# A change to a kernel

A Trainium2 kernel in raw Bass. Each change is traced through the code before it is run; then its result is given, and at the end why.

## The inputs

From the reference program:

~~~python
D_MODEL = 1024
BATCH = 1
SEQ = 512
DEPTH = 1
D_MIX = D_MODEL
D_HGRN = D_MIX // 2
HGRN_HEAD_DIM = 128
HGRN_HEADS = D_HGRN // HGRN_HEAD_DIM
HGRN_CHUNK = 64
D_ATTN = D_MIX - D_HGRN
ATTN_HEAD_DIM = 64
ATTN_HEADS = D_ATTN // ATTN_HEAD_DIM
DILATED_PATTERNS = ((128, 1), (512, 4), (2048, 16))
D_IN_PROJ = 4 * D_HGRN + 3 * D_ATTN
N_EXPERTS = 32
TOP_K = 4
D_EXPERT = D_MODEL
SWIGLU_ALPHA = 1.702
SWIGLU_LIMIT = 7.0
MOE_BLOCK = 128
NORM_EPS = 1e-6
kernel_name = 'hymba_hgrn2_dilated_moe_block'
_drawn_inputs = setup_inputs
def setup_inputs(seed: int = 0) -> dict:
    key = jax.random.key(seed)
    ks = jax.random.split(key, 16)
    f32 = jnp.float32
    nrm = lambda k, shape, scale: jax.random.normal(k, shape, f32) * scale
    return {
        'x': jax.random.normal(ks[0], (BATCH, SEQ, D_MODEL), f32),
        'norm1_g': 1.0 + nrm(ks[1], (DEPTH, D_MODEL), 0.02),
        'w_in': nrm(ks[2], (DEPTH, D_MODEL, D_IN_PROJ), D_MODEL ** -0.5),
        'hgrn_lb_logits': nrm(ks[3], (DEPTH + 1, D_HGRN), 0.5),
        'hgrn_norm_g': 1.0 + nrm(ks[4], (DEPTH, D_HGRN), 0.02),
        'attn_norm_g': 1.0 + nrm(ks[5], (DEPTH, D_ATTN), 0.02),
        'w_out': nrm(ks[6], (DEPTH, D_MIX, D_MODEL), D_MIX ** -0.5),
        'norm2_g': 1.0 + nrm(ks[7], (DEPTH, D_MODEL), 0.02),
        'router_w': nrm(ks[8], (DEPTH, D_MODEL, N_EXPERTS), D_MODEL ** -0.5),
        'router_b': nrm(ks[9], (DEPTH, N_EXPERTS), 0.01),
        'w_up': nrm(ks[10], (DEPTH, N_EXPERTS, D_MODEL, 2 * D_EXPERT), D_MODEL ** -0.5),
        'b_up': nrm(ks[11], (DEPTH, N_EXPERTS, 2 * D_EXPERT), 0.01),
        'w_down': nrm(ks[12], (DEPTH, N_EXPERTS, D_EXPERT, D_MODEL), D_EXPERT ** -0.5),
        'b_down': nrm(ks[13], (DEPTH, N_EXPERTS, D_MODEL), 0.01),
        'final_norm_g': 1.0 + nrm(ks[14], (D_MODEL,), 0.02),
    }
def setup_inputs(seed=0):
    import zlib
    import numpy as np
    out = dict(_drawn_inputs(seed))
    spreads = {}
    factors = {'hgrn_norm_g': 3.163, 'b_up': 8.0, 'b_down': 8.0, 'final_norm_g': 2.872}
    for name, (base, spread) in spreads.items():
        noise = np.random.default_rng([zlib.crc32(name.encode()), seed]).standard_normal(out[name].shape)
        drawn = base * np.exp(spread * noise) if base else spread * noise
        out[name] = __import__('jax').numpy.asarray(drawn.astype(out[name].dtype))
    for name, factor in factors.items():
        out[name] = (out[name] * factor).astype(out[name].dtype)
    return out
~~~

## The kernel

This version passes the check below. Parts that the changes do not touch are left out, as marked.

~~~python
import math
from contextlib import ExitStack
import numpy as np
import concourse.bass as bass
from concourse import mybir
F32 = mybir.dt.float32
F32R = mybir.dt.float32r
BF16 = mybir.dt.bfloat16
I32 = mybir.dt.int32
ALU = mybir.AluOpType
ACT = mybir.ActivationFunctionType
AX = mybir.AxisListType
P = 128
SEQ = 512
TT = SEQ // P
D = 1024
# ... lines 17 to 22 left out
NCH = SEQ // CH
NE = 32
TOPK = 4
# ... lines 26 to 39 left out
STEP = P // 4
BIG, LESS = 3, 2
BLK = BIG * STEP
BIAS_ROWS = 3 * NE
PEELED = 28
AFTER = PEELED
# ... lines 46 to 51 stand in the diff
    cols = {}
    cols["ident"] = (p == f) * 1.0
    cols["ones"] = np.ones((P, P))
    cols["before"] = (p < f) * 1.0
    cols["iota"] = np.broadcast_to(f, (P, P)) * 1.0
    blocks = []
    for delta in range(TT - 1, -1, -1):
        d = P * delta + p - f
        count = np.zeros((P, P))
        for window, dil in PATTERNS:
            count += (d >= 0) & (d % dil == 0) & (d // dil <= window // dil)
        blocks.append(np.where(count > 0, np.log(np.maximum(count, 1)) * DH ** 0.5, NEG))
    cols["pairs"] = np.concatenate(blocks, 1)
    cols["chunk_causal"] = ((p // CH == f // CH) & (p <= f)) * 1.0
    cols["chunk_go"] = np.broadcast_to((np.arange(SEQ) % CH != 0)[None, :], (P, SEQ)) * 1.0
# ... lines 67 to 77 stand in the diff
        at += a.shape[1]
    return np.concatenate(list(cols.values()), 1).astype(np.float32), where
def hybrid_moe_block(nc, x, norm1_g, w_in, lb_logits, hgrn_g, attn_g, w_out, norm2_g, router_w,
                     router_b, w_up, b_up, w_down, b_down, final_g, consts, out, where):
    x = x[0]
# ... lines 83 to 85 left out
    acc_dram = nc.dram_tensor("expert_rows", (SEQ + P, D), F32, kind="Internal").ap()
    normed_dram = nc.dram_tensor("normed_rows", (SEQ + P, D), F32, kind="Internal").ap()
    ctx = ExitStack()
    with ctx:
        sems = {}
        def S(name):
            if name not in sems:
                sems[name] = ctx.enter_context(nc.semaphore(name))
            return sems[name]
        top = [16512]
        def at(name, shape, dt=F32):
            size = int(np.prod(shape[1:])) * (2 if dt is BF16 else 4)
# ... lines 98 to 104 stand in the diff
            a, b = where[name]
            return C[:, a:b]
        ident, ones = cst("ident"), cst("ones")
        bias_up = at("bias_up_parts", [BIAS_ROWS, NF], BF16)
        bias_down = at("bias_down_parts", [BIAS_ROWS, D], BF16)
        pos_t = at("pos_t", [P, TT, NE + 2])
        vals_t = at("vals_t", [P, TT, NE + 2, 2])
        row_t = at("row_t", [P, NE + 2], I32)
        row_f = at("row_f", [P, NE + 2])
        row_s = at("row_twice", [P, NE + 2])
        gate_t = at("gate_t", [P, BIG, NE + 2])
        block_off = at("block_off", [P, MAXX])
        small = at("small", [P, 336])
        CNT = at("counts_i", [P, 2 * MAXX + 8], I32)
        rb_rows = at("rb_rows", [P, NE])
        shared = top[0]
        def over(name, shape, offset, dt=F32):
            return nc.alloc_sbuf_tensor_at(name, shape, dt, offset=offset)
        X = at("x_rows", [P, TT, D])
        ht0 = top[0]
        HT = at("h_T", [P, DK, SEQ])
# ... lines 126 to 128 left out
        F = at("f_T", [P, HH, SEQ])
        K = at("k_T", [P, HH, SEQ])
        Q = at("q_T", [P, HH, SEQ])
        g0 = top[0]
        G = at("gate_T", [P, HH, SEQ])
        v0 = top[0]
        V = at("v_rows", [P, TT, HALF])
        AQ = at("aq_T", [P, 4, SEQ])
        AK = at("ak_T", [P, 4, SEQ])
# ... lines 138 to 142 left out
        QE = at("q_mid", [P, 2, SEQ])
        KE = at("k_mid", [P, 2, SEQ])
        QB = at("q_start", [P, 2, SEQ])
        KD = at("k_end", [P, 2, SEQ])
        B = at("log_decay", [P, SEQ])
        DD = at("decay_to_mid", [P, SEQ])
        DE = at("decay_to_end", [P, SEQ])
# ... lines 150 to 155 left out
        HX = over("h_high", [P, DK, SEQ], ht0, F32R)
        HL = over("h_low", [P, DK, SEQ], shared, F32R)
# ... lines 158 to 169 left out
        assert fk0 + 20480 + 1024 <= g0
# ... lines 171 to 175 left out
        OTH = over("attn_T_high", [P, 4, SEQ], fk0 + 8192, F32R)
        OTL = over("attn_T_low", [P, 4, SEQ], fk0, F32R)
        bias_raw = over("bias_raw", [BIAS_ROWS, NF], hg0 + 30720)
        bias_down_raw = over("bias_down_raw", [BIAS_ROWS, D], hg0 + 4096)
        LG = over("router_work", [P, 8, TT * NE], oa0)
        assert v0 + 32768 <= oa0 and oa0 + 8192 <= hg0
        assert top[0] <= hg0 + 49152
# ... lines 183 to 185 left out
        assert fk0 + 24576 == g0 and g0 + 8192 == v0
        xg0 = v0 + 16384
        XG = over("gathered", [P, D], xg0)
        xs = over("x_slots", [P, DK, BLK], xg0 + 4096)
        LN = over("lin", [P, BIG * 256], xg0 + 7168)
        GL = over("glu", [P, BIG, 256], xg0 + 7168)
        SG = over("sig", [P, BIG * 256], xg0 + 10240)
        As = over("a_slots", [P, BIG, 2 * DNC, STEP], xg0 + 13312)
        As_last = over("a_slots_last", [P, LESS, 2 * DNC, STEP], xg0 + 4096)
        SELT_last = over("token_sel_last", [P, SEQ], xg0, F32R)
        YP = over("y_parts", [P, 2, D], oa0, F32R)
        Y = over("y_rows", [P, D], oa0 + 4096)
        top[0] = hg0 + 49152
        sel0 = top[0]
        SEL = at("slot_sel", [P, TT, P])
        SEL1 = at("slot_sel_next", [P, TT, P])
        BSU = at("bias_sel_up", [BIAS_ROWS, STEP], BF16)
        BSD = at("bias_sel_down", [BIAS_ROWS, STEP], BF16)
        ID = at("expert_ids", [P, NE + 2], I32)
        ES = at("bias_row_at", [P, NE + 1])
# ... lines 206 to 219 stand in the diff
        items = over("item_work", [P, MAXX, NE], sel0)
        itw = over("block_work", [P, 2 * TT, NE], oa0 + 8192)
        XF = over("expert_sums", [P, TT, D], pair_at[OVER_PAIR])
        GF = over("final_g_rows", [P, D], pair_at[OVER_PAIR + 2])
        YF = over("final_out", [P, TT, D], pair_at[OVER_PAIR + 1])
        PS = ctx.enter_context(nc.psum_tensor("psum", [P, 8, 512], F32))
# ... lines 226 to 302 left out
        U = PS[:, 0:BIG, :]
        Yp = PS[:, 4:6, :]
        T = PS[:, 6:8, :].rearrange("p b (k m) -> p (b k) m", m=P)
        Tflat = PS[:, 6:8, :].rearrange("p b f -> p (b f)")
        Uflat = PS[:, 0:BIG, :].rearrange("p b (m f t two) -> p (b m) t f two", m=2, t=4, two=2)
        Yflat = PS[:, 4:6, :].rearrange("p b f -> p (b f)")
        Yp2 = Yflat.rearrange("p (g f) -> p g f", f=256)
        Yp_last = Tflat.rearrange("p (g f) -> p g f", f=256)
        raw_landed = [S(f"raw_landed{s}") for s in range(RAW // 2)]
        chunk_used = S("chunk_used")
        t_full, t_free = S("t_full"), S("t_free")
        sel_ready, idxg_ready = S("sel_ready"), S("idxg_ready")
        slot_ready, turns_ready = S("slot_ready"), S("turns_ready")
        gathered, acc_added, idxs_ready, y_ready = S("gathered"), S("acc_added"), S("idxs_ready"), S("y_ready")
# ... lines 317 to 347 left out
        assert OVER_PAIR * 2 >= NC * NE % RAW
        def groups(p):
            return BIG if p < 2 or (p % 2 == 1 and p < NE - 1) else LESS
        def nth(p):
            if groups(p) == BIG:
                return p if p < 2 else (p + 1) // 2
            return p - (NE - HALVES) if p >= NE - 2 else (p - 2) // 2
        class Place:
            def __init__(self, p):
                self.n, self.nth, self.expert = groups(p), nth(p), p
        HALVES = BIGS = NE // 2
# ... lines 359 to 368 left out
        def quarter(j):
            return slice(j * STEP, (j + 1) * STEP)
        block = ctx.enter_context(nc.Block())
        @block.sync
        def _(sp):
# ... lines 374 to 376 left out
            sp.dma_start(C[:, 0:2 * P], consts[:, 0:2 * P]).then_inc(S("c_in"), 16)
            sp.dma_start(vec_rows[0:8, :], norm1_g.rearrange("o (k p) -> (o k) p", p=P)).then_inc(S("vec_in"), 16)
            sp.dma_start(vec_rows[8:16, :], lb_logits.rearrange("r (k p) -> (r k) p", p=P)).then_inc(S("vec_in"), 16)
            sp.dma_start(vec_rows[16:20, :], hgrn_g.rearrange("o (k p) -> (o k) p", p=P)).then_inc(S("vec_in"), 16)
            sp.dma_start(vec_rows[20:24, :], attn_g.rearrange("o (k p) -> (o k) p", p=P)).then_inc(S("vec_in"), 16)
# ... lines 382 to 388 stand in the diff
                if 3 <= c < 3 + TT + 1:
                    sp.dma_start(acc_dram[(c - 3) * P:(c - 2) * P, :], ZR[:, :]).then_inc(S("zeros_out"), 16)
                if c == 6:
                    for n in range(3):
                        sp.dma_start(bias_raw[n * NE:(n + 1) * NE, :], b_up).then_inc(S("bias_in"), 16)
# ... lines 394 to 408 left out
            def load_pair(q, n, m, e):
# ... lines 410 to 412 left out
                if kind == "up":
                    src = w_up[bass.ds(e, 1), c * P:(c + 2) * P, :].rearrange("e (p t) n -> p (e t n)", t=2)
                else:
                    src = w_down[bass.ds(e, 1), 2 * c * P:2 * (c + 2) * P, :].rearrange("e (p t) n -> p (e t n)", t=4)
                sp.dma_start(pair_raw[q.slot(m) // 2][:, :], src).then_inc(raw_landed[q.slot(m) // 2], 16)
            def step(q, e_up, e_down):
                for n in range(0, NC, 2):
# ... lines 420 to 425 stand in the diff
            full(sp, "oT", 3)
            sp.dma_start(G2[:, :], norm2_g.to_broadcast([P, D])).then_inc(S("g2_in"), 16)
            load_pair(SECOND, 0, 0, 1)
            norv = normed_dram[0:SEQ, :].rearrange("(t p) d -> p t d", p=P)
# ... lines 430 to 440 left out
            def expert_at(n):
                return sp.value_load(ID[0:1, bass.ds(n, 1)], min_val=0, max_val=NE - 1)
            sp.wait_ge(ids_ready, 1)
            for p in range(2, PEELED):
                step(step_chunks(p), expert_at(p), expert_at(p - 1))
            for p in range(AFTER, NE):
                step(step_chunks(p), expert_at(p), expert_at(p - 1))
# ... lines 448 to 454 stand in the diff
                sp.dma_start(XF[:, i, :], accv[:, i, :]).then_inc(S(f"xf_in{i}"), 16)
            sp.wait_ge(S("blocks_known"), 1)
            nx = sp.value_load(CNT[0:1, 0:1], min_val=0, max_val=len(TURNS))
            sp.wait_ge(S("xf_added"), TT)
            for turn, (first, end) in enumerate(TURNS):
                with sp.If(nx > turn):
                    sp.wait_ge(S("items_ready"), 1)
                    with sp.Fori(first, end) as j:
                        ex = sp.value_load(CNT[0:1, bass.ds(j + MAXX, 1)], min_val=0, max_val=NE - 1)
                        step(over_chunks(j), ex, ex)
            more = sp.value_load(CNT[0:1, 1:2], min_val=0, max_val=MAXX)
# ... lines 466 to 473 left out
        def _(pool):
            pool.memset(warm[:, 0:1], 1.0).then_inc(S("warm"), 1)
            pool.memset(ZR[:, :], 0.0).then_inc(S("zero_rows"), 1)
            for m in range(4):
                n, k = m // 2, m % 2 * 2
                pool.wait_ge(S("w_out_high"), m + 1)
                pool.tensor_tensor(WOL[:, 1, n, k:k + 2, :], Wb[:, 1, n, k:k + 2, :], WOH[:, n, k:k + 2, :].bitcast(F32),
                                   ALU.subtract).then_inc(S("w_out_low"), 1)
            def gather(g, col, x_before):
# ... lines 483 to 486 left out
                pool.tensor_copy(IDXG[0:BLK, 0:1], row_t[0:BLK, bass.ds(col, 1)]).then_inc(idxg_ready, 1)
                pool.wait_ge(idxg_ready, g + 1)
                pool.sem_inc(S("gathers_begun"), 1)
                bound = None if x_before is None else SEQ - 1
# ... lines 491 to 503 stand in the diff
            for i in range(TT):
                pool.wait_ge(S(f"normed_out{i}"), 16)
            pool.wait_ge(t_free, ROWS + 1)
            pool.sem_inc(idxg_ready, 2)
            pool.indirect_dma_start(XG[:, :], None, normed_dram, bass.IndirectOffsetOnAxis(IDXG[:, 0:1], 0),
                                    bounds_check=None, oob_is_err=False).then_inc(gathered, 16)
            pool.wait_ge(turns_ready, 1)
            pool.wait_ge(ids_ready, 1)
            gather(2, expert_at(2), X1)
            gather(3, expert_at(3), use_x(2))
            def moe_step(moved, ahead, x_before):
                if moved.n == BIG:
                    scatter(moved)
                if ahead is not None:
                    gather(ahead.expert, expert_at(ahead.expert), x_before)
# ... lines 519 to 527 left out
            nx = pool.value_load(CNT[0:1, 0:1], min_val=0, max_val=len(TURNS))
# ... lines 529 to 549 left out
        def _(act):
# ... lines 551 to 659 left out
            def silu(q, n, up_chunks_end):
# ... lines 661 to 663 left out
                lin, sig = (b[:, 0:n * 256].rearrange("p (m t f) -> p m t f", t=4, f=STEP) for b in (LN, SG))
                act.activation(lin, Uflat[:, 0:2 * n, :, :, 1], ACT.Copy, bias=1.0 / ALPHA, scale=1.0 / ALPHA).then_inc(lin_ready, 1)
                act.activation(sig, Uflat[:, 0:2 * n, :, :, 0], ACT.Silu, scale=ALPHA).then_inc(u_free, 1)
            def expert_at(n):
                return act.value_load(ID[0:1, bass.ds(n, 1)], min_val=0, max_val=NE - 1)
            def y_highs(n, column, banks, part):
                for j in range(4):
                    for g in range(n):
                        ins = act.activation(YP[quarter(g), part, j * 256:(j + 1) * 256], banks[quarter(j), g, :], ACT.Copy,
                                             scale=gate_t[quarter(j), g, bass.ds(column, 1)])
                    ins.then_inc(y_high, 1)
# ... lines 675 to 681 stand in the diff
                        ins = act.activation(Y[quarter(g), j * 256:(j + 1) * 256], Yp2[r, g, :], ACT.Copy,
                                             scale=gate_t[r, g, bass.ds(column, 1)])
                ins.then_inc(y_ready, 1)
            def outputs(q, down_chunks_end):
                if q.n == BIG:
                    y_rows(q.nth, expert_at(q.expert), down_chunks_end)
                else:
                    act.wait_ge(chunk_used, down_chunks_end)
                    if not isinstance(q.nth, int) or q.nth:
                        act.wait_ge(added, q.nth * MOVES)
                    y_highs(LESS, expert_at(q.expert), Yp2, 0)
            def bias_row(buf, row, done):
                act.activation(buf[:, :], ones[0:BIAS_ROWS, 0:STEP], ACT.Copy, scale=row).then_inc(done, 1)
            def of_expert(e):
                return cst("expert_row")[0:BIAS_ROWS, bass.ds(e, 1)]
            def of_place(n):
                return ES[0:BIAS_ROWS, bass.ds(n, 1)]
# ... lines 699 to 711 left out
            act.wait_ge(S("c_rest"), 16)
# ... lines 713 to 725 left out
            act.activation(LG[:, 1, :], LG[:, 1, :], ACT.Exp).then_inc(S("lg_exp"), 1)
# ... lines 727 to 729 left out
            act.activation(xs[:, 0:4, :], T[:, 0:4, 0:BLK], ACT.Copy).then_inc(S("x0_upper"), 1)
# ... lines 731 to 738 left out
                moe_step(p, step_chunks(p), Place(p - 2), groups(p))
            for p in range(AFTER, NE):
                moe_step(p, step_chunks(p), Place(p - 2), groups(p))
            act.wait_ge(chunk_used, END.count(1 - DNC))
# ... lines 743 to 749 stand in the diff
            nx = act.value_load(CNT[0:1, 0:1], min_val=0, max_val=len(TURNS))
            more = act.value_load(CNT[0:1, 1:2], min_val=0, max_val=MAXX)
            for turn, (first, end) in enumerate(TURNS):
                with act.If(nx > turn):
                    with act.Fori(first, end) as j:
                        act.wait_ge(S("items_ready"), 1)
                        ex = act.value_load(CNT[0:1, bass.ds(j + MAXX, 1)], min_val=0, max_val=NE - 1)
                        bias_row(BSU, of_expert(ex), bsu_ready)
                        bias_row(BSD, of_expert(ex), bsd_ready)
                        silu(j + NE, BIG, over_chunks(j).count(UPC))
                        act.wait_ge(chunk_used, over_chunks(j).count(NC))
                        act.wait_ge(added, (j + MOVED) * MOVES)
                        y_highs(BIG, 0, Yp2, 0)
# ... lines 763 to 770 left out
        def _(dve):
# ... lines 772 to 786 left out
            def spread(col, n):
                return col.unsqueeze(2).broadcast_to([P, col.shape[1], n])
# ... lines 789 to 806 left out
            def w_low(c):
                dve.wait_ge(S("w_in_high"), c + 1)
                if V_AT <= c < V_AT + 4:
                    for n in range(2):
                        k = slice(n * DK // 2, (n + 1) * DK // 2)
                        ins = dve.tensor_tensor(WVL[n][:, c - V_AT, :, :], WPR[:, c % 2, k, :], WVH[:, c - V_AT, k, :].bitcast(F32),
                                                ALU.subtract)
                else:
                    ins = dve.tensor_tensor(WPL[:, c % 4, :, :], WPR[:, c % 2, :, :], WPH[:, c % 4, :, :].bitcast(F32), ALU.subtract)
# ... lines 816 to 818 left out
            for k in range(DK):
                dve.wait_ge(S("h_high"), k + 1)
                dve.scalar_tensor_tensor(HL[:, k, :], bank("hT", k), g1c[:, k:k + 1], HX[:, k, :].bitcast(F32),
                                         ALU.mult, ALU.subtract).then_inc(free_sem("hT", k), 1)
# ... lines 823 to 825 left out
            link(dve.tensor_tensor(lbe[:, 0:4], lbc[:, 0:4], lbm, ALU.subtract))
            dve.tensor_tensor(lbe[:, 4:8], lbc[:, 4:8], lbm, ALU.subtract).then_inc(S("lb_shifted"), 1)
# ... lines 828 to 839 left out
            def bias_high(dst, src, rows):
                link(dve.tensor_copy(dst[0:rows, :], src[0:rows, :]))
            def bias_rest(dst, src, rows):
                link(dve.tensor_tensor(src[0:rows, :], src[0:rows, :], dst[0:rows, :], ALU.subtract))
# ... lines 844 to 848 left out
            link(dve.memset(pos_t[:, :, :], -1.0))
# ... lines 850 to 869 left out
            def decays(h):
# ... lines 871 to 874 left out
                link(dve.tensor_tensor_scan(B[:, :], cst("chunk_go"), F[:, h, :], 0.0, ALU.mult, ALU.add))
                bc = chunked(B[:, :])
                mid = bc[:, :, CH // 2 - 1:CH // 2].broadcast_to([P, NCH, CH])
                end = bc[:, :, CH - 1:CH].broadcast_to([P, NCH, CH])
                dve.tensor_tensor(chunked(DE[:, :]), end, bc, ALU.subtract).then_inc(S("decays"), 1)
                dve.tensor_tensor(chunked(DD[:, :]), bc, mid, ALU.subtract).then_inc(S("decays"), 1)
# ... lines 881 to 889 left out
            dve.wait_ge(S("c_rest"), 16)
# ... lines 891 to 894 left out
            for h in range(HH):
                b = h % 2
                full(dve, "sc", h)
                dve.scalar_tensor_tensor(A[:, b, :, :], bank("sc", h).rearrange("p (t m) -> p t m", m=P), 3e38,
                                         cst("chunk_causal").unsqueeze(1).broadcast_to([P, TT, P]), ALU.min, ALU.mult
# ... lines 900 to 947 left out
            def masked_max(h):
                for i in range(TT):
# ... lines 950 to 953 left out
                    dve.tensor_tensor_reduce(E[:, h % 2, EOFF[i]:EOFF[i] + P * (i + 1)], bank("qk", h, i)[:, 0:P * (i + 1)],
                                             cst("pairs")[:, (TT - 1 - i) * P:], 1.0, -3e38, ALU.add, ALU.max,
# ... lines 956 to 1003 left out
            for j in range(4):
                dve.wait_ge(S("attn_high"), j + 1)
                dve.scalar_tensor_tensor(OTL[:, j, :], bank("oT", j), agc[:, j:j + 1], OTH[:, j, :].bitcast(F32),
                                         ALU.mult, ALU.subtract).then_inc(free_sem("oT", j), 1)
            def lgv(n):
                return LG[:, n, :].rearrange("p (t e) -> p t e", e=NE)
# ... lines 1010 to 1023 left out
            def choose(t):
                tile = slice(t * NE, (t + 1) * NE)
                logit, fourth, allowed, same = LG[:, 0, tile], top8[:, t, TOPK - 1:TOPK], rt[:, 0, t:t + 1], rtmp[:, 8:8 + TOPK]
# ... lines 1027 to 1031 left out
                link(dve.tensor_scalar(LG[:, 3, tile], logit, fourth, None, ALU.is_equal))
                link(dve.tensor_scalar(same, top8[:, t, 0:TOPK], fourth, None, ALU.is_equal))
                link(dve.tensor_tensor_scan(LG[:, 4, tile], ones[:, 0:NE], LG[:, 3, tile], 0.0, ALU.mult, ALU.add))
                link(dve.tensor_reduce(allowed, same, AX.X, ALU.add))
                link(dve.scalar_tensor_tensor(LG[:, 4, tile], LG[:, 4, tile], allowed, LG[:, 3, tile], ALU.is_le, ALU.mult))
                dve.scalar_tensor_tensor(LG[:, 2, tile], logit, fourth, LG[:, 4, tile], ALU.is_gt, ALU.add).then_inc(S("selected"), 1)
# ... lines 1038 to 1051 left out
                row_root(i)
                if i < TT - 1:
                    normed(i)
            choose(TT - 1)
            normed(TT - 1)
# ... lines 1057 to 1064 stand in the diff
            link(dve.tensor_copy(counts, bank("pos")[:, TT * NE:TT * NE + NE]))
            def slot_values():
                link(dve.tensor_scalar(pos_t[:, :, 0:NE], lgv(5), -1.0, None, ALU.add))
                link(dve.tensor_tensor(vals_t[:, :, 0:NE, 0:1].rearrange("p t e o -> p t (e o)"), spread(cst("tok"), NE), pos_t[:, :, 0:NE], ALU.subtract))
            def gates():
                dve.wait_ge(S("lg_exp"), 1)
                link(dve.tensor_tensor(LG[:, 1, :], LG[:, 1, :], LG[:, 2, :], ALU.mult))
# ... lines 1072 to 1074 left out
            def order_experts():
                link(dve.scalar_tensor_tensor(key_row, counts, float(NE), cst("iota")[:, 0:NE], ALU.mult, ALU.subtract))
                link(dve.tensor_copy(twice[0:NE, :].rearrange("p (a e) -> p a e", a=4), ident[0:NE, 0:NE].unsqueeze(1).broadcast_to([NE, 4, NE])))
# ... lines 1078 to 1081 left out
                link(dve.tensor_scalar(is_small, rank, float(LARGES), cst("free")[0:NE, 0:1], ALU.is_ge, ALU.mult))
# ... lines 1083 to 1086 left out
                link(dve.tensor_scalar(place, place, cst("free")[0:NE, 0:1], cst("free")[0:NE, 1:2], ALU.mult, ALU.add))
                link(dve.tensor_scalar(perm[0:NE, :], cst("iota")[0:NE, 0:NE + 1], place, None, ALU.is_equal))
                dve.tensor_scalar(diag[0:NE, :], ident[0:NE, 0:NE], is_small, None, ALU.mult).then_inc(order_ready, 1)
            def ordered():
                dve.wait_ge(S("order_full"), 1)
                link(dve.memset(ID[:, NE:NE + 2], NE))
                link(dve.tensor_copy(ES[:, :], Yflat[:, 64:64 + NE + 1]))
                link(dve.tensor_copy(cut_row[:, :], Yflat[:, 128:128 + NE]))
                dve.tensor_scalar(ID[:, 0:NE], Yflat[:, 0:NE], float(SEQ), None, ALU.add).then_inc(ids_ready, 1)
            last = small[:, 128:160]
            def further_blocks():
                ext, cnt = small[:, 96:128], small[:, 160:192]
                link(dve.scalar_tensor_tensor(cnt, cut_row[:, :], float(STEP), counts, ALU.mult, ALU.add))
                link(dve.tensor_scalar(ext, cnt, float(BLK), None, ALU.is_gt))
                for k in range(2, FURTHER + 1):
                    link(dve.scalar_tensor_tensor(ext, cnt, float(k * BLK), ext, ALU.is_gt, ALU.add))
                link(dve.tensor_tensor_scan(last, ones[:, 0:NE], ext, 0.0, ALU.mult, ALU.add))
                turns = ext[:, 0:len(TURNS)]
                link(dve.tensor_scalar(turns, cst("turn_from"), last[:, NE - 1:NE], None, ALU.is_lt))
                link(dve.tensor_reduce(cnt[:, 0:1], turns, AX.X, ALU.add))
                link(dve.tensor_tensor(turns, turns, cst("turn_size"), ALU.mult))
                link(dve.tensor_reduce(cnt[:, 1:2], turns, AX.X, ALU.add))
                dve.tensor_copy(CNT[:, 0:2], cnt[:, 0:2]).then_inc(S("blocks_known"), 1)
            def block_starts():
                lasts = last.unsqueeze(1).broadcast_to([P, MAXX, NE])
                link(dve.tensor_tensor(items[:, :, :], lasts, spread(cst("item"), NE), ALU.is_le))
# ... lines 1113 to 1115 left out
                link(dve.scalar_tensor_tensor(block_off[:, :], block_off[:, :], -1.0, cst("item"), ALU.add, ALU.subtract))
                link(dve.tensor_scalar(block_off[:, :], block_off[:, :], -float(BLK), None, ALU.mult))
            def block_offsets():
                experts = cst("iota")[:, 0:NE].unsqueeze(1).broadcast_to([P, MAXX, NE])
                link(dve.tensor_tensor(items[:, :, :], experts, spread(itf[:, :], NE), ALU.is_equal))
                link(dve.tensor_tensor(items[:, :, :], items[:, :, :], cut_row[:, :].unsqueeze(1).broadcast_to([P, MAXX, NE]), ALU.mult))
                link(dve.tensor_reduce(itf2[:, :], items[:, :, :], AX.X, ALU.add))
                link(dve.scalar_tensor_tensor(block_off[:, :], itf2[:, :], float(STEP), block_off[:, :], ALU.mult, ALU.subtract))
                link(dve.tensor_scalar(itf2[:, :], itf[:, :], float(NE), -float(8 * SEQ), ALU.is_ge, ALU.mult))
                link(dve.tensor_tensor(block_off[:, :], block_off[:, :], itf2[:, :], ALU.add))
                link(dve.tensor_scalar(itf[:, :], itf[:, :], float(NE - 1), None, ALU.min))
            def block_values():
                place_of, over_of = itw[:, 0:TT, :], itw[:, TT:2 * TT, :]
                cuts = cut_row[:, :].unsqueeze(1).broadcast_to([P, TT, NE])
                link(dve.scalar_tensor_tensor(place_of, cuts, float(STEP), pos_t[:, :, 0:NE], ALU.mult, ALU.add))
                link(dve.tensor_scalar(over_of, place_of, float(BLK), None, ALU.is_ge))
                for k in range(2, FURTHER + 1):
                    link(dve.scalar_tensor_tensor(over_of, place_of, float(k * BLK), over_of, ALU.is_ge, ALU.add))
                link(dve.scalar_tensor_tensor(place_of, over_of, -float(BLK), place_of, ALU.mult, ALU.add))
                link(dve.tensor_tensor(vals_t[:, :, 0:NE, 0:1].rearrange("p t e o -> p t (e o)"), spread(cst("tok"), NE), place_of, ALU.subtract))
                dve.tensor_copy(CNT[:, MAXX:2 * MAXX], itf[:, :]).then_inc(S("items_ready"), 1)
            def make_sel(col, offset=None):
                for i in range(TT):
                    p_col = pos_t[:, i, bass.ds(col, 1)]
                    if offset is None:
                        ins = dve.tensor_scalar(SEL[:, i, :], cst("iota"), p_col, None, ALU.is_equal)
                    else:
                        ins = dve.tensor_scalar(SEL[:, i, :], cst("iota"), p_col, offset, ALU.subtract, ALU.is_equal)
                    ins.then_inc(sel_ready, 1)
            def gate_rows(src, cols):
                for g in range(BIG):
                    for j in range(4):
                        ins = dve.tensor_copy(gate_t[j * STEP:(j + 1) * STEP, g, cols], src[g * STEP:(g + 1) * STEP, :])
                return ins
            def slot_rows(use, col):
                dve.wait_ge(t_full, use + 1)
                dump = cst("dump_row")[:, 0:1]
                dve.tensor_tensor(row_f[:, bass.ds(col, 1)], Tflat[:, 0:1], dump, ALU.add)
                dve.tensor_tensor(row_t[:, bass.ds(col, 1)], Tflat[:, 0:1], dump, ALU.add).then_inc(slot_ready, 1)
# ... lines 1155 to 1161 stand in the diff
                link(dve.tensor_tensor_scan(LG[:, 4, :], cst("tile_go"), sel, 0.0, ALU.mult, ALU.add))
                link(dve.tensor_tensor(LG[:, 4, :], LG[:, 4, :], sel, ALU.mult))
                grid = TW.rearrange("p k t e -> p k (t e)")
                turn = cst("iota")[:, 1:1 + TOPK].unsqueeze(2).broadcast_to([P, TOPK, TT * NE])
                link(dve.tensor_tensor(grid, LG[:, 4, :].unsqueeze(1).broadcast_to([P, TOPK, TT * NE]), turn, ALU.is_equal))
                for n in range(2):
                    for k in range(TOPK):
                        dve.tensor_tensor(TB[:, k, :, :, n:n + 1].rearrange("p t e o -> p t (e o)"), TW[:, k, :, :],
                                          vals_t[:, :, 0:NE, n:n + 1].rearrange("p t e o -> p t (e o)"), ALU.mult)
                dve.tensor_tensor(TP.rearrange("p k t e -> p k (t e)"), grid, pos.unsqueeze(1).broadcast_to([P, TOPK, TT * NE]), ALU.mult
                                  ).then_inc(S("turn_values"), 1)
# ... lines 1173 to 1184 stand in the diff
                for g in range(LESS):
                    for half in range(2):
                        dve.tensor_scalar(row_s[quarter(2 * half + g), 0:NE], rows[quarter(g), 0:NE, 0], dump[quarter(g), :], None, ALU.add)
                gate_rows(rows[:, 0:NE, 1], slice(0, NE)).then_inc(S("turn_gates"), 1)
                for t in range(TT):
                    ins = dve.tensor_scalar(tokens[:, t * P:(t + 1) * P], cst("iota"), float(t * P), None, ALU.add)
                link(ins)
            def x_rows(use, n):
                dve.wait_ge(t_full, use + 1)
                dve.tensor_copy(xs[:, :, 0:n * STEP], T[:, :, 0:n * STEP]).then_inc(t_free, 1)
# ... lines 1195 to 1206 left out
            def y_lows(q, n, column, banks, part):
                for j in range(4):
                    dve.wait_ge(y_high, q * 4 + (j + 1))
                    c = slice(j * 256, (j + 1) * 256)
                    for g in range(n):
                        low = YP[quarter(g), 1, c] if n == BIG else YP[quarter(LESS + g), part, c]
                        ins = dve.scalar_tensor_tensor(low, banks[quarter(j), g, :], gate_t[quarter(g), g, bass.ds(column, 1)],
                                                       YP[quarter(g), part, c].bitcast(F32), ALU.mult, ALU.subtract)
                    if j % 2:
                        ins.then_inc(y_low, 1)
            def token_sels(n, column, sel):
                rows, row = (slice(0, BLK), row_f) if n == BIG else (slice(0, P), row_s)
                dve.tensor_scalar(sel[rows, :], tokens[rows, :], row[rows, bass.ds(column, 1)], None, ALU.is_equal).then_inc(token_sel, 1)
# ... lines 1220 to 1224 left out
                for m in range(MOVES):
                    dve.wait_ge(moved, q * MOVES + (m + 1))
                    add_part(by_tile(m), banks[m % len(banks)]).then_inc(added, 1)
            def expert_at(n):
                return dve.value_load(ID[0:1, bass.ds(n, 1)], min_val=0, max_val=NE - 1)
# ... lines 1230 to 1236 stand in the diff
                        ins = dve.tensor_scalar(Y[quarter(g), j * 256:(j + 1) * 256], Yp2[r, g, :],
                                                gate_t[r, g, bass.ds(column, 1)], None, ALU.mult)
                ins.then_inc(y_ready, 1)
            def outputs(q, down_chunks_end, banks):
                if q.n == BIG:
                    y_rows(q.nth, expert_at(q.expert), down_chunks_end)
                else:
                    y_lows(q.nth, LESS, expert_at(q.expert), Yp2, 0)
                    add_moved(q.nth, banks)
            def moe_step(p, q, moved, before, n, n_next, also=()):
                if moved is not None:
                    outputs(moved, q.count(0), MOVE_BANKS)
                if before.n == LESS:
                    token_sels(LESS, expert_at(before.expert), SELT)
# ... lines 1251 to 1255 left out
                for blocks in also:
                    blocks()
                dve.wait_ge(chunk_used, q.count(NC))
                a_rows(p, n, As)
# ... lines 1260 to 1266 stand in the diff
            dve.tensor_copy(xs[:, 4:DK, :], T[:, 4:DK, 0:BLK]).then_inc(t_free, 1)
            ordered()
            next_rows()
            gates()
# ... lines 1271 to 1285 left out
            nx = dve.value_load(CNT[0:1, 0:1], min_val=0, max_val=len(TURNS))
            last_column = expert_at(NE - 1)
            y_lows(HALVES - 2, LESS, expert_at(NE - 2), Yp2, 0)
# ... lines 1289 to 1308 left out
            for turn, (first, end) in enumerate(TURNS):
                with dve.If(nx > turn):
                    with dve.Fori(first, end) as j:
                        ex = dve.value_load(CNT[0:1, bass.ds(j + MAXX, 1)], min_val=0, max_val=NE - 1)
                        make_sel(ex, block_off[:, bass.ds(j, 1)])
                        slot_rows(j * 2 + OVER, 0)
                        x_rows(j * 2 + (OVER + 1), BIG)
                        swiglu(j + NE, BIG)
                        a_rows(j + NE, BIG, As)
                        token_sels(BIG, 0, SELT)
                        y_lows(j + HALVES, BIG, 0, Yp2, 0)
# ... lines 1320 to 1325 left out
        def _(pe):
# ... lines 1327 to 1354 left out
            def project(g, j):
                c = 4 * GORDER.index(g) + j
                rows = g in ("v", "av")
                pe.wait_ge(S("w_in_low"), c - j + 4 if rows else c + 1)
                o = begin(g, j)
                for k in range(DK):
                    if c == 0:
                        freed(pe, "hT", k)
                    for h_part, w_part in ((HL, WPH), (HX, WPH), (HX, WPL)):
# ... lines 1364 to 1367 left out
                        if rows:
# ... lines 1369 to 1485 left out
            def attn_share(i, n):
                o = begin("x2", i, n)
                s = slice(i * P, (i + 1) * P)
                for rows, low_w in ((OTH, False), (OTH, True), (OTL, False)):
                    if rows is OTL and i + n == 0:
                        for j in range(4):
                            freed(pe, "oT", j)
                    for k in range(4):
                        w = WOL[:, 1, n, k, :] if low_w else WOH[:, n, k, :]
                        ins = pe.matmul(o, rows[:, k, s], w, start=(k == 0 and rows is OTH and not low_w),
                                        stop=(k == 3 and rows is OTL))
# ... lines 1497 to 1511 left out
            def places(t):
                o = begin("pos") if t == 0 else bank("pos")
                counts_of = o[:, 0:(TT + 1) * NE].rearrange("p (t e) -> p t e", e=NE)
                sel = LG[:, 2, t * NE:(t + 1) * NE]
                pe.wait_ge(S("selected"), t + 1)
                pe.matmul(counts_of[:, t, :], cst("before"), sel, start=(t == 0), stop=False, skip_group_check=True)
                ins = pe.matmul(counts_of[:, t + 1:, :], ones, sel.unsqueeze(1).broadcast_to([P, TT - t, NE]), start=False,
# ... lines 1519 to 1538 left out
            def select(n, use, col):
                pe.wait_ge(sel_ready, n * TT + TT)
                pe.wait_ge(t_free, use)
                for i in range(TT):
                    ins = pe.matmul(Tflat[:, 0:2], SEL[:, i, :], vals_t[:, i, bass.ds(col, 1), :].rearrange("p a b -> p (a b)"),
                                    start=(i == 0), stop=(i == TT - 1))
                ins.then_inc(t_full, 1)
            def next_rows():
                pe.wait_ge(sel_ready, 2 * TT)
                pe.wait_ge(t_free, ROWS)
                for i in range(TT):
                    ins = pe.matmul(Tflat[:, 0:2], SEL1[:, i, :], vals_t[:, i, 1:3, 0], start=(i == 0), stop=(i == TT - 1))
                ins.then_inc(t_full, 1)
            def turns():
                pe.wait_ge(S("turn_sels"), 1)
                pe.wait_ge(ids_ready, 1)
                for i in range(TT):
                    for k in range(TOPK):
                        ins = pe.matmul(Yflat[0:BLK, 512:512 + 2 * NE], TA[:, k, i, :], TB[:, k, i, :, :].rearrange("p e o -> p (e o)"),
                                        start=(i + k == 0), stop=(i + k == TT + TOPK - 2))
                ins.then_inc(S("turn_rows"), 1)
            def order():
                pe.wait_ge(order_ready, 1)
                pe.matmul(Yflat[:, 0:NE], cst("tok")[0:NE, 0:1].broadcast_to([NE, P]), perm[0:NE, 0:NE], start=True, stop=True)
                pe.matmul(Yflat[:, 64:64 + NE + 1], twice[0:NE, :], perm[0:NE, :], start=True, stop=True)
                pe.matmul(Yflat[:, 128:128 + NE], ones[0:NE, :], diag[0:NE, :], start=True, stop=True).then_inc(S("order_full"), 1)
            def x_transposed(g, use, n):
                pe.wait_ge(gathered, g * 16)
                pe.wait_ge(t_free, use)
                pe.sem_inc(S("row_turns"), 1)
                rows = n * STEP
                for k in range(DK):
                    at_k = k // 2 * 2 * P + k % 2
                    ins = pe.transpose(T[:, k, 0:rows], XG[0:rows, at_k:at_k + 2 * P - 1:2], ident[0:rows, 0:rows])
# ... lines 1573 to 1580 left out
            def up_bias_products(n):
                for g in range(n):
                    for j in range(4):
                        pe.matmul(U[quarter(j), g, :], BSU[:, :], up_columns(bias_up, j), start=True, stop=False)
            def up_chunk(q, c, n):
# ... lines 1586 to 1588 left out
                for g in range(n):
                    for j in range(4):
                        ins = pe.matmul(U[quarter(j), g, :], xs[:, c, quarter(g)], up_columns(w, j), start=False, stop=(c == UPC - 1))
                ins.then_inc(chunk_used, 1)
            def down_bias(p, n, y_free, banks=Yp2):
# ... lines 1594 to 1597 left out
                for g in range(n):
                    for j in range(4):
                        pe.matmul(banks[quarter(j), g, :], BSD[:, :], bias_down[:, j * 256:(j + 1) * 256], start=(g % 2 == 0), stop=False,
                                  skip_group_check=True)
            def down_chunk(q, m, c, n, slots=As, banks=Yp2):
                if c % 2 == 0:
                    pe.wait_ge(raw_landed[q.slot(m) // 2], q.landed(m))
                for h in range(2):
                    for g in range(n):
                        for j in range(4):
                            at_w = h * D + j * 256
                            ins = pe.matmul(banks[quarter(j), g, :], slots[:, g, 2 * c + h, :], raw[q.slot(m)][:, at_w:at_w + 256],
# ... lines 1610 to 1630 left out
            def moe_step(p, q, moved, n_before, n, n_next):
                up_bias(p, n)
                pe.wait_ge(t_free, use_x(p) + 1)
# ... lines 1634 to 1651 left out
            for i in range(TT):
                pe.wait_ge(sel_ready, i + 1)
# ... lines 1654 to 1662 left out
            for c in range(UPC):
                if c == 4:
                    pe.wait_ge(t_free, X0 + 1)
# ... lines 1666 to 1695 left out
            for turn, (first, end) in enumerate(TURNS):
                with pe.If(nx > turn):
                    with pe.Fori(first, end) as j:
# ... lines 1699 to 1706 left out
                        pe.wait_ge(t_free, j * 2 + (OVER + 2))
# ... lines 1708 to 1715 left out
def kernel(**inputs):
# ... lines 1717 to 1721 left out
    consts, where = shape_constants()
# ... lines 1723 to 1729 left out
~~~

## The check

Each version is built for the chip and then run in the instruction-level simulator with its race detector on. The run must end, and the outputs must be finite and agree with the reference within bounds. A version can fail by a data race, a semaphore race, a deadlock, NaN or inf, wrong values, a read of memory that it has not written, or a refusal by the build. The simulator fills memory that was never written with NaN and refuses most reads of bytes that still belong to an earlier tile.

## Change 1, to the kernel above

~~~diff
--- before.py
+++ after.py
@@ -46,6 +46,10 @@
 OVER_PAIR = 3
 MOVES = 2 * TT
 FURTHER = -(-(SEQ + STEP) // BLK) - 1
+def rank_of_slot():
+    s = np.arange(STEP)
+    inner = s // 4 + 8 * np.array([0, 2, 1, 3])[s % 4]
+    return np.concatenate([inner + g * STEP for g in range(BIG)] + [np.arange(BLK, P)])
 def shape_constants():
     p = np.arange(P)[:, None]
     f = np.arange(P)[None, :]
@@ -67,11 +71,12 @@
     cols["tile_go"] = np.broadcast_to((np.arange(TT * NE) % NE != 0)[None, :], (P, TT * NE)) * 1.0
     cols["free"] = np.concatenate([p >= 2, np.where(p < 2, p, 0)], 1) * 1.0
     cols["tok"] = P * np.arange(TT)[None, :] + p - SEQ
-    cols["dump_row"] = np.concatenate([SEQ + p, 0 * p], 1)
+    cols["dump_row"] = np.concatenate([SEQ + p, SEQ + rank_of_slot()[:, None]], 1)
     cols["expert_row"] = (p % NE == np.arange(NE + 2)[None, :]) * 1.0
     cols["item"] = np.broadcast_to(np.arange(MAXX)[None, :], (P, MAXX)) * 1.0
     cols["turn_from"] = np.broadcast_to(np.array([a for a, _ in TURNS])[None, :], (P, len(TURNS))) * 1.0
     cols["turn_size"] = np.broadcast_to(np.array([b - a for a, b in TURNS])[None, :], (P, len(TURNS))) * 1.0
+    cols["slot_rank"] = np.broadcast_to(rank_of_slot()[None, :], (P, P)) * 1.0
     at, where = 0, {}
     for name, a in cols.items():
         where[name] = (at, at + a.shape[1])
@@ -98,7 +103,7 @@
             t = nc.alloc_sbuf_tensor_at(name, shape, dt, offset=top[0])
             top[0] += -(-size // 32) * 32
             return t
-        CW = max(b for _, b in where.values())
+        CW = where["slot_rank"][0]
         c0 = top[0]
         C = at("shape_consts", [P, CW])
         def cst(name):
@@ -206,14 +211,15 @@
         cut_row = at("cut_row", [P, NE])
         itf2 = at("item_small", [P, MAXX])
         IDXG = at("gather_rows", [P, 1], I32)
-        IDXS = at("scatter_rows", [P, 1], I32)
+        IDXS = at("scatter_rows", [P, BIG], I32)
         assert top[0] <= nc.sbuf_usable_end, (top[0], nc.sbuf_usable_end)
         order_work = over("order_work", [P, 8 * NE], oa0 + 4096)
         TW = over("turn_work", [P, TOPK, TT, NE], oa0 + 4096)
         TP = over("turn_pos_work", [P, TOPK, TT, NE], oa0 + 6144)
         TA = over("turn_sel", [P, TOPK, TT, BLK], oa0)
         spent = c0 + 4 * where["pairs"][0]
-        assert where["chunk_go"][1] - where["pairs"][0] >= 1024
+        assert where["chunk_go"][1] - where["pairs"][0] >= 1024 + P
+        slot_rank = over("slot_ranks", [P, P], spent + 4096)
         TB = over("turn_vals", [P, TOPK, TT, NE, 2], spent)
         tokens = over("token_numbers", [P, SEQ], spent)
         SELT = over("token_sel", [P, SEQ], spent + 2048, F32R)
@@ -382,7 +388,7 @@
             sp.dma_start(vec_rows[24:32, :], norm2_g.rearrange("o (k p) -> (o k) p", p=P)).then_inc(S("vec_in"), 16)
             for c in range(4 * len(GORDER)):
                 if c == 2:
-                    sp.dma_start(C[:, 2 * P:], consts[:, 2 * P:]).then_inc(S("c_rest"), 16)
+                    sp.dma_start(C[:, 2 * P:], consts[:, 2 * P:CW]).then_inc(S("c_rest"), 16)
                     sp.dma_start(rb_rows[:, :], router_b.to_broadcast([P, NE])).then_inc(S("rb_in"), 16)
                     sp.wait_ge(S("zero_rows"), 1)
                     sp.dma_start(normed_dram[SEQ:SEQ + P, :], ZR[:, :]).then_inc(S("zeros_out"), 16)
@@ -420,6 +426,7 @@
                     load_pair(q, n, n, e_up if n < UPC else e_down)
             load_pair(FIRST, 6, 6, 0)
             freed(sp, "gT", HH - 1)
+            sp.dma_start(slot_rank[:, :], consts[:, CW:CW + P]).then_inc(S("slot_rank_in"), 16)
             for n in range(0, 6, 2):
                 load_pair(FIRST, n, n, 0)
             sp.wait_ge(S("attn_read"), AH)
@@ -448,7 +455,7 @@
             e31 = expert_at(NE - 1)
             for n in range(UPC, NC, 2):
                 load_pair(END, n, n - UPC, e31)
-            sp.wait_ge(acc_added, BIGS * 16)
+            sp.wait_ge(acc_added, BIGS * BIG * 16)
             sp.wait_ge(chunk_used, step_chunks(NE - 1).count(0))
             accv = acc_dram[0:SEQ, :].rearrange("(t p) d -> p t d", p=P)
             for i in range(TT):
@@ -491,13 +498,17 @@
                 pool.indirect_dma_start(XG[:, :], None, normed_dram, bass.IndirectOffsetOnAxis(IDXG[:, 0:1], 0),
                                         bounds_check=bound, oob_is_err=False).then_inc(gathered, 16)
             def scatter(q):
-                pool.tensor_copy(IDXS[0:BLK, 0:1], row_t[0:BLK, bass.ds(expert_at(q.expert), 1)]).then_inc(idxs_ready, 1)
+                column = expert_at(q.expert)
+                for g in range(BIG):
+                    ins = pool.tensor_copy(IDXS[0:STEP, g:g + 1], row_t[quarter(g), bass.ds(column, 1)])
+                ins.then_inc(idxs_ready, 1)
                 pool.wait_ge(y_ready, q.nth * 2 + 2)
                 pool.wait_ge(idxs_ready, q.nth + 1)
                 pool.sem_inc(S("scatters_begun"), 1)
-                pool.indirect_dma_start(acc_dram, bass.IndirectOffsetOnAxis(IDXS[0:BLK, 0:1], 0), Y[0:BLK, :], None,
-                                        compute_op=ALU.add, bounds_check=SEQ - 1, oob_is_err=False).then_inc(acc_added, 16)
-                pool.wait_ge(acc_added, q.nth * 16 + 16)
+                for g in range(BIG):
+                    pool.indirect_dma_start(acc_dram, bass.IndirectOffsetOnAxis(IDXS[0:STEP, g:g + 1], 0), Y[quarter(g), :], None,
+                                            compute_op=ALU.add, bounds_check=SEQ - 1, oob_is_err=False).then_inc(acc_added, 16)
+                pool.wait_ge(acc_added, (q.nth + 1) * BIG * 16)
             def expert_at(n):
                 return pool.value_load(ID[0:1, bass.ds(n, 1)], min_val=0, max_val=NE)
             pool.wait_ge(S("zeros_out"), 16 * (TT + 2))
@@ -675,7 +686,7 @@
             def y_rows(nth, column, down_chunks_end):
                 act.wait_ge(chunk_used, down_chunks_end)
                 if not isinstance(nth, int) or nth:
-                    act.wait_ge(acc_added, nth * 16)
+                    act.wait_ge(acc_added, nth * BIG * 16)
                 for g in range(BIG):
                     for j in range(2):
                         r = quarter(j)
@@ -743,7 +754,7 @@
             bias_row(BSD, of_place(NE - 1), bsd_ready)
             outputs(Place(NE - 2), END.count(0))
             last_column = expert_at(NE - 1)
-            act.wait_ge(acc_added, BIGS * 16)
+            act.wait_ge(acc_added, BIGS * BIG * 16)
             act.wait_ge(chunk_used, END.count(DNC))
             y_highs(LESS, last_column, Yp_last, 1)
             act.wait_ge(S("blocks_known"), 1)
@@ -1057,8 +1068,9 @@
             full(dve, "pos")
             dve.wait_ge(S("selected"), TT)
             link(dve.scalar_tensor_tensor(LG[:, 5, :], bank("pos")[:, 0:TT * NE], 1.0, LG[:, 2, :], ALU.add, ALU.mult))
+            dve.wait_ge(S("slot_rank_in"), 16)
             for i in range(TT):
-                dve.tensor_scalar(SEL[:, i, :], cst("iota"), LG[:, 5, i * NE:i * NE + 1], -1.0, ALU.subtract, ALU.is_equal
+                dve.tensor_scalar(SEL[:, i, :], slot_rank[:, :], LG[:, 5, i * NE:i * NE + 1], -1.0, ALU.subtract, ALU.is_equal
                                   ).then_inc(sel_ready, 1)
             largest = top8[:, :, 0:1].broadcast_to([P, TT, NE])
             dve.tensor_tensor(lgv(1), lgv(0), largest, ALU.subtract).then_inc(S("lg_shifted"), 1)
@@ -1155,7 +1167,7 @@
                 gate_rows(Tflat[:, 1:2], slice(0, 1)).then_inc(t_free, 1)
             def next_rows():
                 dve.wait_ge(t_full, ROWS + 1)
-                dve.tensor_tensor(IDXG[:, 0:1], Tflat[:, 0:1], cst("dump_row")[:, 0:1], ALU.add).then_inc(t_free, 1)
+                dve.tensor_tensor(IDXG[:, 0:1], Tflat[:, 0:1], cst("dump_row")[:, 1:2], ALU.add).then_inc(t_free, 1)
             def turn_values():
                 sel, pos = LG[:, 2, :], LG[:, 7, :]
                 link(dve.tensor_scalar(pos, LG[:, 5, :], -1.0, None, ALU.add))
@@ -1173,12 +1185,12 @@
                 dve.wait_ge(S("turn_values"), 1)
                 link(dve.tensor_reduce(turn_pos, TP.rearrange("p k t e -> p (k t) e"), AX.X, ALU.add))
             def turn_sels():
-                dve.tensor_tensor(TA.rearrange("p k t m -> p (k t) m"), cst("iota")[:, 0:BLK].unsqueeze(1).broadcast_to([P, TOPK * TT, BLK]),
+                dve.tensor_tensor(TA.rearrange("p k t m -> p (k t) m"), slot_rank[:, 0:BLK].unsqueeze(1).broadcast_to([P, TOPK * TT, BLK]),
                                   spread(turn_pos, BLK), ALU.is_equal).then_inc(S("turn_sels"), 1)
             def turn_rows():
                 dve.wait_ge(S("turn_rows"), 1)
                 rows = Yflat[0:BLK, 512:512 + 2 * NE].rearrange("p (e two) -> p e two", two=2)
-                dump = cst("dump_row")[:, 0:1]
+                dump = cst("dump_row")[:, 1:2]
                 dve.tensor_copy(row_t[:, NE:NE + 2], dump.broadcast_to([P, 2]))
                 dve.tensor_scalar(row_t[0:BLK, 0:NE], rows[:, 0:NE, 0], dump[0:BLK, :], None, ALU.add).then_inc(turns_ready, 1)
                 dve.tensor_scalar(row_f[0:BLK, 0:NE], rows[:, 0:NE, 0], dump[0:BLK, :], None, ALU.add)
@@ -1230,7 +1242,7 @@
             def y_rows(nth, column, down_chunks_end):
                 dve.wait_ge(chunk_used, down_chunks_end)
                 if not isinstance(nth, int) or nth:
-                    dve.wait_ge(acc_added, nth * 16)
+                    dve.wait_ge(acc_added, nth * BIG * 16)
                 for g in range(BIG):
                     for j in range(2, 4):
                         r = quarter(j)
@@ -1260,7 +1272,7 @@
             order_experts()
             slot_values()
             for i in range(TT):
-                dve.tensor_scalar(SEL1[:, i, :], cst("iota"), pos_t[:, i, 1:2], None, ALU.is_equal).then_inc(sel_ready, 1)
+                dve.tensor_scalar(SEL1[:, i, :], slot_rank[:, :], pos_t[:, i, 1:2], None, ALU.is_equal).then_inc(sel_ready, 1)
             for i in range(TT):
                 dve.wait_ge(S(f"normed_out{i}"), 16)
             dve.wait_ge(t_full, X0 + 1)
~~~

### Trace

1. The diff, in order.
- `rank_of_slot()`: new permutation of 128 slots.
- Constants: `dump_row` column 1 goes from zeros to `SEQ + rank`; `slot_rank` is appended last.
- `CW` becomes `where["slot_rank"][0]`.
- `IDXS` goes from [P,1] to [P,BIG]; `slot_rank` is laid over `spent + 4096`; the assert grows by P.
- sync: the rest of the constants stops at `CW`; a new DMA fills `slot_rank` and raises `slot_rank_in`; one wait becomes `BIGS * BIG * 16`.
- gpsimd `scatter`: three index copies and three accumulating DMAs.
- scalar and vector: `acc_added` waits multiplied by BIG.
- vector: `SEL`, `SEL1` and `TA` compare with `slot_rank`; `next_rows` and `turn_rows` add column 1.

2. The permutation. STEP = 32. For s = 0,1,2,3,4 `inner` is 0,16,8,24,1; for s = 31 it is 7+24 = 31. Each residue of s%4 supplies eight consecutive values, so 0..31 is hit once. Groups add 0, 32, 64 and slots 96..127 keep their number. A slot below 64 holds a rank below 64, so LESS places (64 slots) and BIG places (96) hold the same sets of tokens as before.

3. Does the token number survive? `slot_values` makes token − SEQ − pos. A slot s is selected where `slot_rank[s] == pos`, so the matmul yields token − SEQ − rank(s). `turn_rows` and `next_rows` add `SEQ + rank(s)`, giving the token exactly; an empty slot gives SEQ + rank, at most 639, inside the SEQ + P rows of `normed_dram`. `row_s` adds `dump[quarter(g), :]` to `rows[quarter(g)]`, the same slots. Gates come from the same `rows`. The numbers balance.

4. Place 0: `slot_rank - LG5 == -1`. LG5 is pos+1 for a selected token and 0 otherwise; an unselected token would need rank −1, which never occurs. Its gathered order therefore matches its later `row_t` column, filled through `TA`, which uses the same ranks.

5. Overflow blocks: `make_sel` keeps `cst("iota")` and `slot_rows` keeps `dump_row[:, 0:1]`. `block_values` rewrites `vals_t` with `place_of`, a rank inside the block, and iota slots match that. Overflow starts at rank 64 or 96, both whole groups, so mixing permuted and plain slots loses no token.

6. Could a remaining reader need the old zeros of column 1? Every printed use before the change takes `[:, 0:1]`; uses in left-out lines cannot be seen.

7. Layout. `slot_rank` is the last key, so `CW` equals the old total width and `C` keeps its size. Pairs is 4×128 = 512 columns, chunk_causal 128, chunk_go 512: 1152, and the assert asks 1024+128 = 1152, met exactly. `TB` is 4·4·32·2 = 1024 floats, ending at byte 4096; `tokens` plus `SELT` also end there. `slot_rank` is bytes 4096..4607, clear of them. `IDXS` is 12 bytes, still padded to 32, so nothing else moves.

8. Who used those bytes earlier? They are the last 128 columns of chunk_go, read by `dve.tensor_tensor_scan(B[:, :], cst("chunk_go"), ...)` in `decays(h)`, h = 0..3. They were written by the `c_rest` DMA at c == 2. The new DMA on sync follows `freed(sp, "gT", HH - 1)`. Is the last scan finished by then? The bank table, who raises the gT semaphore, and where `decays` is called are left out. The wait stands after the loop over all projection chunks and before the loads of raw slots 0 to 5, so it marks a late point, but the printed lines do not connect it to the fourth scan. This remains a possible data race, not shown.

9. Reads of the new bytes: `dve.wait_ge(S("slot_rank_in"), 16)` precedes the four `SEL` instructions; `SEL1` and `turn_sels` run on the vector engine after it. One DMA raises the semaphore to 16. Its 128 partitions come whole before the wait passes. Nothing is read unwritten.

10. The index copies. `IDXS[0:32, g]` takes `row_t[quarter(g), col]`: starts 0, 32, 64, legal SBUF partitions, same int32 dtype. Only the third copy raises `idxs_ready`. Can it finish ahead of the first two? The Trainium skill's GPSIMD page says consecutive Pool instructions do not form a barrier between cores, while its TensorE page gives each Q7 strict FIFO. All three write partitions 0..31 for the same cores, none reads another's output, so the third's completion covers the earlier ones. `row_t` for these columns is finished on the vector engine and `turns_ready` is waited on before.

11. Reuse of `IDXS`: the next scatter's copies come after `pool.wait_ge(acc_added, (q.nth + 1) * BIG * 16)`, so all three readers are done.

12. Counting `acc_added`. BIG places are 0, 1 and odd 3..29: 16, equal to BIGS. Scatter nth=0 ends at 48, nth=1 at 96, nth=15 at 768 = 16·3·16. `y_rows` with nth=1 waits 48, with nth=15 waits 720; the final sync and scalar waits are 768. Three DMAs share a semaphore in flight, but no printed wait lies between multiples of 48, so none can be met by a partial set. A later scatter cannot add early because of the wait in step 11.

13. Three accumulates together into `acc_dram`. The Trainium skill's DMA page warns that an accumulate loses another write to the same bytes landing between its read and write. Can two name one row? Within one expert each token has one rank, hence one slot; live rows of the three groups are disjoint, and dump rows, 512 and up, fall above `bounds_check=SEQ - 1` and are dropped. Across experts the wait separates them. Real bytes do not collide. A detector counting the whole `acc_dram` operand for each DMA would object; nothing printed says it does.

14. Source `Y[quarter(g), :]` is written wholly by scalar (j 0,1) and vector (j 2,3) before `y_ready` reaches nth·2+2, and rewritten only after 48 per scatter. A group with every index dropped is new in kind (ranks 64..95 of a short expert); the completion rule is the same as with partly dropped rows, though the skill does not spell out that case.

15. Weighing. Arithmetic, layout, waits and counts agree. The riskiest new access is the `slot_rank` DMA over chunk_go, guarded by `freed(sp, "gT", HH - 1)`, whose link to the scans is unseen; next is the trio of unordered accumulates, closed by distinct tokens and the bounds check. If it fails, a data race is the likeliest form. The forecast is a pass.

Verdict before the run: it passes the check (chance of passing: 66 in 100).

### Result

The version failed with a data race.

~~~text
RaceCondition: Serialization hazard (Pool instruction with Q7 core 2 reading SBUF partitions 32-47 then Pool instruction with Q7 core 0 reading SBUF partitions 32-47): the earlier instruction completes at semaphore $132 >= 48 and engine Pool has only waited for $132 >= 32 when the current instruction issues; two Q7 cores both reading, or both writing, the same 16 SBUF partitions at the same time can corrupt data and hang the Pool engine (seen on trn2 hardware). Make the Pool engine wait for the earlier instruction's completion before it issues the current one.
Earlier instruction:
I-2250 :  PL DMACopy out=[dt.float32@gathered_121_set:[[1024, 128], [1, 1024]]] in=[dt.float32@normed_rows_set:[[1024, 640], [1, 1024]], dt.int32@gather_rows_139_set:[[1, 128], [1, 1]], R[Pool_val_511_2248]] queue=qPoolDynamic mode=Copy oob_is_err=False cce_op=AluOpType.bypass single_packet=False ant_dge_precooked=False  update:S[gathered]+=16
Current instruction:
I-2265 :  PL TensorCopy out=[dt.int32@scatter_rows_140_set+1:[[3, 32], [1, 1]]] in=[dt.int32@row_t_54_set:R[Pool_tmp_2270][[34, 32], [1, 1]]] 
~~~

## Trying a fix

The earlier instruction is the gather DMA for place 3. Gathers 1, 2 and 3 raise `gathered` to 16, 32 and 48, and its `IDXG[:, 0:1]` operand puts partitions 32-47 on core 2. The current instruction writes column 1 of `IDXS`: the g=1 copy of the first scatter, reading `row_t[quarter(1), ...]` from start partition 32, so core 0 serves 32-47. Pool has waited only for 32. Before the change, the copy started at partition 0 and kept partitions on their native cores; the per-group `tensor_copy` set this off, and g=2 at partition 64 slips likewise. A repair that keeps the shifted copies must wait for the latest issued gather before them. Every scatter needs it, so `gather` records its number and `scatter` waits for that count, without assuming the left-out schedule.

~~~diff
--- before.py
+++ after.py
@@ -487,4 +487,5 @@
                 pool.tensor_tensor(WOL[:, 1, n, k:k + 2, :], Wb[:, 1, n, k:k + 2, :], WOH[:, n, k:k + 2, :].bitcast(F32),
                                    ALU.subtract).then_inc(S("w_out_low"), 1)
+            latest_gather = [1]
             def gather(g, col, x_before):
                 if x_before is not None:
@@ -498,6 +499,8 @@
                 pool.indirect_dma_start(XG[:, :], None, normed_dram, bass.IndirectOffsetOnAxis(IDXG[:, 0:1], 0),
                                         bounds_check=bound, oob_is_err=False).then_inc(gathered, 16)
+                latest_gather[0] = g
             def scatter(q):
                 column = expert_at(q.expert)
+                pool.wait_ge(gathered, latest_gather[0] * 16)
                 for g in range(BIG):
                     ins = pool.tensor_copy(IDXS[0:STEP, g:g + 1], row_t[quarter(g), bass.ds(column, 1)])
~~~

The first scatter now waits for `gathered` 48 before its copies, and later scatters for their newest gather. That DMA is already issued, so the wait needs no later work and cannot deadlock. The following gather copy is separated from the shifted copies by `idxs_ready`. The remaining risk is a fault hidden behind this one: three accumulating DMAs into `acc_dram` in flight, which a detector may judge by whole operand although their live rows differ. A pass is somewhat likelier than not. Chance of passing: 70 in 100.

The patched version passed the check.

The run confirms that waiting for the newest gather removes the reported hazard; the patched version was not run on a chip. The patch cures the fault and keeps the three-part scatter. It gives up the overlap of an unfinished gather with the index copies, even g = 0, which starts at partition 0 and needs no wait. "Every scatter needs it" is unproven: it rests on left-out `moe_step` calls. No other shifted Pool copy is printed.

## Why change 1 failed

The deciding rule comes from the message: two Q7 cores must not both read, or both write, the same 16 SBUF partitions at once. A Pool compute instruction counts its cores from its operand's start partition. That the two instructions read different tensors does not help, since the rule goes by partitions.

Before the change, the `row_t[0:BLK, ...]` copy started at partition 0, so each core kept its own 16 partitions even beside an unfinished gather. The hazard is real on trn2, so a run on a chip could also corrupt data or hang the Pool engine; no chip run is shown.

The trace in hindsight. Step 10 stopped short: "starts 0, 32, 64, legal SBUF partitions", then "All three write partitions 0..31 for the same cores". Both hold, but they do not clear the copies of a clash with an unfinished gather. It checked the input starts only for legality, and it considered cores only on the output side and for the order of the three copies among themselves. It never asked which core reads 32–63 when an operand starts at 32, nor which Pool instruction might still be running on those partitions.

The printed code showed the changed starts and the pending gather; the message gives the rule on cores that joins them. `gather` ends in an indirect DMA with `.then_inc(gathered, 16)` and no wait after it, and `moe_step` opens with `scatter(moved)`.

Step 15 therefore ranked the wrong risks, and its claim that the waits agree passed over the missing wait on `gathered`. The patch touches neither step 8's possible `slot_rank` race nor step 13's accumulates, and the patched version drew no objection. The counts in step 12 hold: 16 scatters of 48 make 768.

To carry over. When a Pool compute instruction's operand starts at a partition other than 0, map its Q7 cores from that start. Then compare each 16-partition group, reads with reads and writes with writes, against every Pool instruction before or after it, gathers included, that no wait on completion separates from it. The hazard is there only where two different cores serve the same group.
